# A change to a kernel

A Trainium2 kernel in raw Bass. Each change is traced through the code before it is run; then its result is given, and at the end why.

## The inputs

From the reference program:

~~~python
D_MODEL = 1024
BATCH = 1
SEQ = 256
DEPTH = 2
N_HEADS = 16
HEAD_DIM = D_MODEL // N_HEADS
ROPE_THETA = 10000.0
NORM_EPS = 1e-6
PLE_DIM = 256
N_MIXERS = 2
N_MOBA_LAYERS = (DEPTH + 1) // 2
N_NSA_LAYERS = DEPTH // 2
NEG_INF = -1e30
FORCE_SCORE = 1e30
MOBA_BLOCK = 256
MOBA_TOPK = 3
MOBA_Q_CHUNK = 16
MOBA_IN = 4 * D_MODEL
NSA_KV_GROUPS = 4
NSA_HEADS_PER_GROUP = N_HEADS // NSA_KV_GROUPS
NSA_KV_DIM = NSA_KV_GROUPS * HEAD_DIM
NSA_N_BRANCH = 3
CMP_LEN = 32
CMP_STRIDE = 16
CMP_HIDDEN = 4 * HEAD_DIM
SEL_BLOCK = 64
SEL_TOPN = 16
WINDOW = 512
NSA_Q_CHUNK = 64
NSA_IN = D_MODEL + 2 * NSA_N_BRANCH * NSA_KV_DIM + NSA_N_BRANCH * N_HEADS + D_MODEL
DEPTH_2 = 1
CHUNK = 64
MIX_WIDTH = D_MODEL
LRU_WIDTH = MIX_WIDTH // 2
LRU_BLOCKS = 8
LRU_BLOCK = LRU_WIDTH // LRU_BLOCKS
CONV_WIDTH = 4
LRU_C = 8.0
ATT_WIDTH = MIX_WIDTH - LRU_WIDTH
ATT_HEADS = 8
ATT_HEAD_DIM = ATT_WIDTH // ATT_HEADS
LEFT_CHUNKS = 8
BAND_CHUNKS = LEFT_CHUNKS + 1
REL_CLIP = 128
MEM_LEN = 256
def setup_inputs(seed=0):
    out = dict(first_inputs(seed))
    for name, value in second_inputs(seed + 1).items():
        if name != "x":
            out[name + "_2"] = value
    return out
def setup_inputs(seed=0):
    import zlib
    import numpy as np
    out = dict(_drawn_inputs(seed))
    spreads = {}
    factors = {'norm_gain': 6.655,
     'moba_q_gain': 8.0,
     'moba_k_gain': 8.0,
     'nsa_q_gain': 8.0,
     'nsa_k_gain': 8.0,
     'ple_gate_gain': 64.0,
     'gate_a_b_2': 64.0,
     'gate_x_b_2': 64.0,
     'norm_grp_a_2': 30.632,
     'norm_grp_b_2': 32.336,
     'norm_cross_2': 8.0,
     'norm_mem_2': 8.0,
     'norm_ffn_2': 28.376,
     'norm_final_2': 7.966,
     'norm_mix_2': 8.0,
     'conv_b_2': 8.0,
     'expert_u_2': 2.77}
    for name, (base, spread) in spreads.items():
        noise = np.random.default_rng([zlib.crc32(name.encode()), seed]).standard_normal(out[name].shape)
        drawn = base * np.exp(spread * noise) if base else spread * noise
        out[name] = __import__('jax').numpy.asarray(drawn.astype(out[name].dtype))
    for name, factor in factors.items():
        out[name] = (out[name] * factor).astype(out[name].dtype)
    return out
~~~

## The kernel

This version passes the check below. Parts that the changes do not touch are left out, as marked.

~~~python
import numpy as np
import concourse.bass as bass
from concourse import mybir
from contextlib import ExitStack
FP32 = mybir.dt.float32
F32R = mybir.dt.float32r
U32 = mybir.dt.uint32
ALU = mybir.AluOpType
ACT = mybir.ActivationFunctionType
AX = mybir.AxisListType
P = 128
T = 256
TT = T // P
D = 1024
KT = D // P
CW = 512
HEADS, HD = 16, 64
GROUPS = 4
EPS = 1e-6
NEG = -1e30
UC = CW // 2
UNIT = KT * UC
RING = 4
NCMP, CMP_LEN, CMP_STRIDE = 15, 32, 16
N_KEYS = 128
PH = 8
XRING = 3
XBODY = 6
NL = 2 + XBODY * 16
NA = N_KEYS - NL
# ... lines 31 to 50 left out
    at, out = 0, {}
# ... lines 52 to 62 left out
def build(nc, x_d, mem_d, keep_d, tab_d, sml_d, frt_d, final_d, w_d, sk_d, ex_d, out_d):
    ctx = ExitStack()
    with ctx:
        def sb(name, shape, dt=FP32):
            return ctx.enter_context(nc.sbuf_tensor(name, shape, dt))
        def sem(name):
            return ctx.enter_context(nc.semaphore(name))
        arena = sb("arena", [P, N_KEYS * T])
        raw = sb("raw", [P, 2, UNIT])
        whi = sb("whi", [P, 2, UNIT], F32R)
        wlo = sb("wlo", [P, 2, UNIT], F32R)
# ... lines 74 to 79 left out
        ghi = sb("ghi", [P, 2, T], F32R)
        glo = sb("glo", [P, 2, T], F32R)
# ... lines 82 to 85 left out
        xslots = [raw[:, 0, :], raw[:, 1, :], xw[:, :]]
# ... lines 87 to 92 left out
        S = arena[:, base + 14336:base + 16384]
        at_tab = base + 16384
        tab = arena[:, at_tab:at_tab + NTAB]
        sml = arena[:, at_tab + NTAB:at_tab + NTAB + NSML]
        frt = arena[:, at_tab + NTAB + NSML:at_tab + NTAB + NSML + NFRT]
# ... lines 98 to 108 left out
        half_of = tb("half")
# ... lines 110 to 118 left out
        ss, var, root, rinv, tmp = (sc8[:, 16 * i:16 * i + 16] for i in range(5))
# ... lines 120 to 125 left out
        sp = arena[:, at_tab + NTAB + NSML + NFRT:at_tab + NTAB + NSML + NFRT + 24].rearrange("p (a b) -> p a b", b=4)
# ... lines 127 to 130 left out
        bank = [ctx.enter_context(nc.psum_tensor(f"bank{i}", [P, 512], FP32)) for i in range(8)]
        w_loaded = [sem(f"w_loaded{i}") for i in range(RING)]
        x_loaded, tab_loaded, frt_loaded, mem_loaded = sem("x_loaded"), sem("tab_loaded"), sem("frt_loaded"), sem("mem_loaded")
        sk_loaded, final_loaded = sem("sk_loaded"), sem("final_loaded")
        hi_ready, lo_ready = sem("hi_ready"), sem("lo_ready")
        hThi_ready = sem("hThi_ready")
        hTlo_pool, hTlo_dve = sem("hTlo_pool"), sem("hTlo_dve")
        uhi_ready, ulo_ready, vhi_ready, vlo_ready, ghi_ready, glo_ready = (
            sem(n) for n in ("uhi_ready", "ulo_ready", "vhi_ready", "vlo_ready", "ghi_ready", "glo_ready"))
        iota_ready = sem("iota_ready")
        hotA, hotG, hotB, x_kept = sem("hotA"), sem("hotG"), sem("hotB"), sem("x_kept")
        ex_loaded = [sem(f"ex_loaded{i}") for i in range(XRING)]
        proj_done, takenA, takenV = sem("proj_done"), sem("takenA"), sem("takenV")
        rows_ready, tr_done, tr_taken = sem("rows_ready"), sem("tr_done"), sem("tr_taken")
        ss_ready, var_ready, root_ready = sem("ss_ready"), sem("var_ready"), sem("root_ready")
        scale_ready = sem("scale_ready")
        s_done, m_ready, p_ready, pt_done, pt_ready, o_done, o_taken = (
            sem(n) for n in ("s_done", "m_ready", "p_ready", "pt_done", "pt_ready", "o_done", "o_taken"))
        ple_done, ple_taken = sem("ple_done"), sem("ple_taken")
        z_ready, gl_done, gl_exp = sem("z_ready"), sem("gl_done"), sem("gl_exp")
        hid_gelu, hidT_done, hidT_ready, cmp_done = (sem(n) for n in ("hid_gelu", "hidT_done", "hidT_ready", "cmp_done"))
        cmp_ready = sem("cmp_ready")
        sq_ready, roped, turn_loaded = sem("sq_ready"), sem("roped"), sem("turn_loaded")
        dup_done, dup_taken = sem("dup_done"), sem("dup_taken")
        lam_a, lam_v, xc_ready, ri_done, ri_exp, u_ready, t_ready, y_ready = (
# ... lines 156 to 161 stand in the diff
        wm_taken = sem("wm_taken")
        a_done, a_gelu, g_ready, v_done = sem("a_done"), sem("a_gelu"), sem("g_ready"), sem("v_done")
        out_ready, out_stored = sem("out_ready"), sem("out_stored")
        vchain, achain = sem("vchain"), sem("achain")
        block = ctx.enter_context(nc.Block())
        odd_moba = [rows[:, b // 4, 256 * (b % 4):256 * (b % 4) + T] for b in range(8)]
# ... lines 168 to 200 left out
        vmix = arena[:, base + 11264:base + 12288].rearrange("p (t n) -> p t n", t=TT)
# ... lines 202 to 298 left out
        def tr_rows(src, out, gain):
            for t in range(TT):
                for h in range(2):
                    yield dict(blocks=[src[:, t, P * (4 * h + b):P * (4 * h + b) + P] for b in range(4)],
                               at=(slice(None), slice(4 * h, 4 * h + 4), slice(P * t, P * t + P)),
                               out=out[:, 4 * h:4 * h + 4, P * t:P * t + P],
                               gain=None if gain is None else sm(gain)[:, 4 * h:4 * h + 4], rows=t + 1)
# ... lines 306 to 352 left out
              ("sel0", list(tr_sel(0)), 1),
              ("sel1", list(tr_sel(1)), 1)]
        NAMES = [n for n, _, _ in TR]
        def tr_base(name):
            i = NAMES.index(name)
            return sum(len(g) for _, g, _ in TR[:i]), sum(r for _, _, r in TR[:i])
# ... lines 359 to 365 stand in the diff
            sp_.dma_start(x, x_d).then_inc(x_loaded, 16)
            sp_.dma_start(keep[:, :], keep_d).then_inc(tab_loaded, 16)
            sp_.dma_start(sml, sml_d).then_inc(tab_loaded, 16)
            def load(u):
                if u >= RING:
                    if u - RING in SPLIT_UNITS:
                        sp_.wait_ge(lo_ready, split_before(u - RING) + 1)
                    else:
                        sp_.wait_ge(proj_done, u - RING + 1)
                sp_.dma_start(slots[u % RING], w_d[2 * ORDER[u // 2] + u % 2]).then_inc(w_loaded[u % RING], 16)
            for u in range(RING):
                load(u)
            sp_.dma_start(tab, tab_d).then_inc(turn_loaded, 16)
            for u in range(RING, 2 * NCHUNK):
                if u == RING + 4:
                    sp_.dma_start(frt, frt_d).then_inc(frt_loaded, 16)
                if u == 2 * first_of("mem_k"):
                    sp_.wait_ge(tr_done, tr_all("grp"))
                    sp_.wait_ge(y_ready, 1)
                    sp_.dma_start(OR, mem_d).then_inc(mem_loaded, 16)
                if u == 2 * first_of("query"):
                    sp_.wait_ge(o_done, FIRST_JOB[3] + len(PHASES[3]))
                    sp_.dma_start(subk.rearrange("p b n -> p (b n)"), sk_d).then_inc(sk_loaded, 16)
                load(u)
            for i in range(NA):
                if i < 2:
                    sp_.wait_ge(lo_ready, len(SPLIT_UNITS) - 3)
                elif i < 4:
                    sp_.wait_ge(lo_ready, len(SPLIT_UNITS) - 2)
# ... lines 395 to 421 stand in the diff
            with engine.Fori(0, (T // 4 - 4) // 12) as g:
# ... lines 423 to 434 stand in the diff
            def transposes(name):
                groups, signals = tr_base(name)
                for i, g in enumerate(TR[NAMES.index(name)][1]):
                    n = groups + i
                    pe.wait_ge(rows_ready, signals + g["rows"])
                    if n >= 2:
                        pe.wait_ge(tr_taken, n - 1)
                    for b, src in enumerate(g["blocks"]):
                        last = nc.tensor.transpose(bank[4 + n % 2][:, P * b:P * b + P], src, ident)
                    last.then_inc(tr_done, 1)
            def products(out, hi_pairs, lo_pairs, lo_wait):
                for k, (lhs, rhs) in enumerate(hi_pairs):
                    mm(out, lhs, rhs, start=(k == 0), stop=False)
                lo_wait()
                for k, (lhs, rhs) in enumerate(lo_pairs):
                    last = mm(out, lhs, rhs, start=False, stop=(k == len(lo_pairs) - 1))
                return last
            def project(c, between=None):
# ... lines 453 to 457 left out
                for half in range(2):
                    u = 2 * c + half
                    if half == 1 and between is not None:
                        between()
                    pe.wait_ge(hi_ready, split_before(u) + 1)
                    wh, wl = (w[:, half, :].rearrange("p (k n) -> p k n", k=KT) for w in (whi, wlo))
# ... lines 464 to 466 left out
                    for i, j in order:
# ... lines 468 to 470 left out
                        if i == 2 and stage[0] is not None:
# ... lines 472 to 474 left out
                        for k in range(KT):
                            first, final = i == 0 and k == 0, i == 2 and k == KT - 1
                            if c in ACROSS:
                                last = mm(bank[2 * (c % 2) + half][:, T * j:T * j + T], w[:, k, P * j:P * j + P],
                                          h[:, k, :], start=first, stop=final)
                            else:
                                last = mm(bank[2 * (c % 2) + j][:, UC * half:UC * half + UC],
                                          h[:, k, P * j:P * j + P], w[:, k, :], start=first, stop=final)
                    last.then_inc(proj_done, 1)
            stage = [None]
            def project_all(name):
                for c in range(first_of(name), first_of(name) + RUN.count(name)):
# ... lines 487 to 490 left out
            def ple(layer):
                if layer == 0:
                    pe.wait_ge(frt_loaded, 16)
                for half in range(2):
# ... lines 495 to 644 left out
            for q in range(5):
                if q < 4:
                    project(first_of("query") + q)
                if q > 0:
                    pe.wait_ge(takenA, taken_before(first_of("query") + q, "A"))
                    for t in range(TT):
# ... lines 651 to 653 left out
                        for b in range(4 * q - 4, 4 * q):
                            last = mm(bank[6 + n % 2][:, P * (b % 4):P * (b % 4) + P], QP[:, b, P * t:P * t + P],
                                      subk[:, b, :], start=True, stop=True)
                        last.then_inc(sc_done, 1)
            for t in range(TT):
                for h in range(2):
                    last = mm(bank[2 * t + h][:, :], ident, x[:, t, CW * h:CW * h + CW], start=True, stop=False,
                              skip_group_check=True)
            last.then_inc(x_kept, 1)
            for i in range(NA):
                pe.wait_ge(auhi_ready, i + 1)
# ... lines 665 to 668 left out
                h, l = (w[i % 4].rearrange("p (k n) -> p k n", k=KT) for w in (ahi, alo))
                products(bank[6 + i % 2][:, 0:T], [(h[:, k, :], t[:, k, :]) for k in range(KT) for t in (hThi, hTlo)],
                         [(l[:, k, :], hThi[:, k, :]) for k in range(KT)],
                         lambda: pe.wait_ge(aulo_ready, i + 1)).then_inc(aa_done, 1)
# ... lines 673 to 675 left out
            pe.wait_ge(aa_gelu, NA)
            pe.wait_ge(tr_taken, tr_all("sel1"))
            def w_group(r, b, ge, at):
                ge(hotA, 1)
                ge(hotG, 1)
                ge(hotB, 1)
                ge(wt_taken, 8 - 2)
                ge(wm_taken, -2)
                for j in range(4):
                    last = mm(wbank[b][:, P * j:P * j + P], onehot[:, r, 0, j, :], onehot[:, r, 1, j, :],
                              start=True, stop=True)
                last.then_inc(wt_done, 1)
            w_groups(pe, w_group)
            def act_tile(j):
                h, l = (w[:, j % 2, 0:D].rearrange("p (k n) -> p k n", k=KT) for w in (whi, wlo))
# ... lines 691 to 720 stand in the diff
            before = {2 * first_of(chunk) + (2 if first_of(chunk) else 1): stage for stage, chunk in SPLIT.items()}
            for s, u in enumerate(SPLIT_UNITS):
                if u in before:
                    n0 = parts_before(before[u])
                    for i, g in enumerate(TR[NAMES.index(before[u])][1][:2]):
                        pool.wait_ge(hThi_ready, n0 + i + 1)
                        G.tensor_tensor(hTlo[g["at"]], hT[g["at"]], hThi[g["at"]], ALU.subtract).then_inc(hTlo_pool, 1)
                pool.wait_ge(hi_ready, s + 1)
                G.tensor_tensor(wlo[:, u % 2, :], slots[u % RING], whi[:, u % 2, :], ALU.subtract).then_inc(lo_ready, 1)
            def gate_rows(r, gate):
# ... lines 731 to 736 stand in the diff
            pool.wait_ge(tr_taken, tr_all("sel1"))
            def w_group(r, b, ge, at):
                ge(hot_ready, 1)
                gate_rows(r, gates[:, r, at(0), 0:3] if isinstance(at(0), int)
                          else gates[:, r, at(0), 0:3].rearrange("p g j -> p (g j)"))
            w_groups(pool, w_group)
        @block.scalar
        def _(act):
            A = nc.scalar.activation
            count = [0, 0, 0]
            def step(ins):
                count[0] += 1
                ins.then_inc(achain, 1)
                act.wait_ge(achain, count[0])
            def roots(n):
                count[1] += 1
                act.wait_ge(var_ready, count[1])
                A(root[:, 0:n], var[:, 0:n], ACT.Sqrt).then_inc(root_ready, 1)
            def squares(src, width, parts=1, scratch=S):
                for t in range(TT):
                    for q in range(parts):
                        last = A(scratch[:, 0:width], src[:, t, width * q:width * q + width], ACT.Square,
                                 accum_out=ss[:, parts * t + q:parts * t + q + 1])
                        if not (t == TT - 1 and q == parts - 1):
                            step(last)
                last.then_inc(ss_ready, 1)
            def split():
                if count[2] == len(SPLIT_UNITS):
                    return
                u = SPLIT_UNITS[count[2]]
                count[2] += 1
                act.wait_ge(w_loaded[u % RING], 16 * (u // RING + 1))
                if count[2] > 2:
                    act.wait_ge(proj_done, SPLIT_UNITS[count[2] - 3] + 1)
                A(whi[:, u % 2, :], slots[u % RING], ACT.Copy).then_inc(hi_ready, 1)
# ... lines 772 to 774 left out
            def take(c, func=ACT.Copy, scale=1.0, split_first=True):
                if c not in ACROSS and split_first:
                    split_on(c)
                for j, dst in enumerate(destinations(c)):
# ... lines 779 to 782 left out
                    if c in ROPED:
# ... lines 784 to 786 left out
                        A(sq[n % 2][:, j, 0:ROPE_COLS[n]], src[:, 0:ROPE_COLS[n]], ACT.Square,
# ... lines 788 to 806 left out
            def attention(phase):
                jobs, n0 = PHASES[phase], FIRST_JOB[phase]
                for i in range(len(jobs) + 2):
                    if phase == 1:
                        last_gates(i)
                    if i < len(jobs):
# ... lines 813 to 816 left out
                        A(Psb[n % 3][:, 0:j["nk"]], Msb[n % 2][:, 0:j["nk"]], ACT.Exp, bias=mx[:, n % 4:n % 4 + 1],
                          scale=-1.0, accum_out=sum_of(j)).then_inc(p_ready, 1)
                    if i >= 2:
# ... lines 820 to 823 left out
                        A(PTsb[n % 2][:, 0:j["nk"] // P, :],
                          bank[4 + n % 2][:, 0:j["nk"]].rearrange("p (b q) -> p b q", q=P), ACT.Copy).then_inc(pt_ready, 1)
# ... lines 826 to 865 left out
            for v in range(2):
                act.wait_ge(hidT_done, v + 1)
                A(hidT[v], bank[6 + v][:, 0:256], ACT.Copy).then_inc(hidT_ready, 1)
# ... lines 869 to 873 left out
            A(S[:, 0:HD], bank[6][:, 256:256 + HD], ACT.Square, accum_out=ss[:, 0:1]).then_inc(sq_ready, 1)
# ... lines 875 to 908 left out
            for j in range(2):
                last = A(high2[j], lb[:, 2 * j:2 * j + 2, :], ACT.Sqrt)
# ... lines 911 to 913 left out
            act.wait_ge(y_ready, 1)
            squares(OR, 512, 2)
            roots(4)
            split_on(first_of("mix_out"))
            act.wait_ge(mem_loaded, 16)
            squares(OR, D)
            roots(2)
            split_on(first_of("mix_out") + 1)
            act.wait_ge(takenV, taken_before(first_of("mem_k"), "V"))
            squares(x, D, scratch=QT.rearrange("p b t -> p (b t)"))
            roots(2)
# ... lines 925 to 931 left out
            squares(x, D)
            roots(2)
            for q in range(5):
                if q < 4:
                    take(first_of("query") + q)
                if q > 0:
                    for t in range(TT):
                        n = 2 * (q - 1) + t
                        act.wait_ge(sc_done, n + 1)
                        A(SCR[:, t, 4 * q - 4:4 * q, :], bank[6 + n % 2][:, :].rearrange("p (b n) -> p b n", b=4),
                          ACT.Copy).then_inc(wt_taken, 1)
            def ahead_hi(i):
                act.wait_ge(aex_loaded[i % 4], 16 * (i // 4 + 1))
                if i < 4:
                    act.wait_ge(proj_done, 2 * NCHUNK - 1 + i // 2)
                else:
                    act.wait_ge(aa_done, i - 3)
                A(ahi[i % 4], aslots[i % 4], ACT.Copy).then_inc(auhi_ready, 1)
            for i in range(4):
                ahead_hi(i)
# ... lines 952 to 959 stand in the diff
            W4 = arena[:, 0:T * NL].rearrange("p (n g r t) -> p r g t n", g=T // 16, r=4, t=4)
            gates = idxT[:, 2, :].rearrange("p (g r j) -> p r g j", r=4, j=4)
            act.wait_ge(tr_taken, tr_all("sel1"))
            def gate_row(r, gate):
                A(onehot[:, r, 0, 3, :], onehot[:, r, 0, 3, :], ACT.Copy, scale=gate).then_inc(hotG, 1)
            def w_out(b, to):
                A(to, wbank[b][:, :].rearrange("p (t n) -> p t n", t=4)[:, :, 0:NL], ACT.Copy).then_inc(wt_taken, 1)
            def w_group(r, b, ge, at):
                ge(hot_ready, 1)
                if isinstance(at(0), int):
                    gate_row(r, gates[:, r, at(0), 3:4])
                    if r > 0:
                        ge(wt_done, 0)
                        w_out((b - 1) % 3, W4[:, r - 1, at(1)])
                else:
                    gate_row(r, gates[:, r, at(0), 3:4].rearrange("p g j -> p (g j)"))
                    ge(wt_done, 0)
                    w_out((b - 1) % 3, W4[:, (r - 1) % 4, at(1)].rearrange("p g t n -> p (g t) n"))
            w_groups(act, w_group)
# ... lines 979 to 1017 stand in the diff
            count = [0, 0]
            def step(ins):
                count[0] += 1
                ins.then_inc(vchain, 1)
                dve.wait_ge(vchain, count[0])
            def rsqrt(n, inv):
                count[1] += 1
                V.tensor_scalar(var[:, 0:n], ss[:, 0:n], inv, EPS, ALU.mult, ALU.add).then_inc(var_ready, 1)
                dve.wait_ge(root_ready, count[1])
                step(V.reciprocal(rinv[:, 0:n], root[:, 0:n]))
                step(V.tensor_tensor(tmp[:, 0:n], rinv[:, 0:n], rinv[:, 0:n], ALU.mult))
                step(V.tensor_tensor(tmp[:, 0:n], tmp[:, 0:n], var[:, 0:n], ALU.mult))
                step(V.tensor_scalar(tmp[:, 0:n], tmp[:, 0:n], -0.5, 1.5, ALU.mult, ALU.add))
                step(V.tensor_tensor(rinv[:, 0:n], rinv[:, 0:n], tmp[:, 0:n], ALU.mult))
            squared = [0]
            def row_norm(src, dst, width, parts, signal=rows_ready):
                squared[0] += 1
                dve.wait_ge(ss_ready, squared[0])
                rsqrt(TT * parts, 1.0 / width)
                for t in range(TT):
                    for q in range(parts):
                        at = slice(width * q, width * q + width)
                        last = V.tensor_scalar(dst[:, t, at], src[:, t, at], rinv[:, parts * t + q:parts * t + q + 1],
                                               None, ALU.mult)
                    last.then_inc(signal, 1)
            def row_scale(factor):
                squared[0] += 1
                dve.wait_ge(ss_ready, squared[0])
                rsqrt(TT, 1.0 / D)
                V.tensor_copy(x_scale, rinv[:, 0:TT])
                V.tensor_scalar(x_scale2, rinv[:, 0:TT], factor, None, ALU.mult).then_inc(scale_ready, 1)
            def take_transposed(name):
                n0 = tr_base(name)[0]
                for i, g in enumerate(TR[NAMES.index(name)][1]):
# ... lines 1052 to 1060 left out
                    elif g["gain"] is None:
# ... lines 1062 to 1067 left out
                        V.tensor_copy(hThi[g["at"]], hT[g["at"]]).then_inc(hThi_ready, 1)
                dve.wait_ge(tr_taken, tr_all(name))
                if name in SPLIT:
                    dve.wait_ge(hThi_ready, parts_all(name))
                    for g in TR[NAMES.index(name)][1][2:]:
                        V.tensor_tensor(hTlo[g["at"]], hT[g["at"]], hThi[g["at"]], ALU.subtract).then_inc(hTlo_dve, 1)
            def inverse_root(k, y):
                step(V.tensor_scalar(var[:, 0:k], ss[:, 0:k], 1.0 / HD, EPS, ALU.mult, ALU.add))
                step(V.tensor_scalar(root[:, 0:k].bitcast(U32), var[:, 0:k].bitcast(U32), 1, None, ALU.logical_shift_right))
# ... lines 1077 to 1118 left out
            def attention(phase):
# ... lines 1120 to 1131 left out
                for i in range(len(jobs) + 4):
# ... lines 1133 to 1142 left out
                    if second and second[1] is not None:
                        j, gates, factor, total, o, weighted = second
                        dve.wait_ge(vchain, count[0])
                        issue(V.tensor_tensor(factor, factor, gates, ALU.mult))
                    if i < len(jobs):
# ... lines 1148 to 1152 left out
                        V.tensor_tensor_reduce(out=Msb[n % 2][:, 0:j["nk"]], in0=bank[6 + n % 2][:, 0:j["nk"]],
                                               in1=j["mask"], scale=-j["scale"], scalar=1e29 * j["scale"],
                                               op0=ALU.add, op1=ALU.min, accum_out=mx[:, c:c + 1]).then_inc(m_ready, 1)
                    if first or second or third:
                        dve.wait_ge(vchain, count[0])
# ... lines 1158 to 1170 left out
                dve.wait_ge(vchain, count[0])
# ... lines 1172 to 1178 left out
            def add_to_x(name):
                for i in range(2):
                    c = first_of(name) + i
                    for t in range(TT):
                        dve.wait_ge(proj_done, 2 * c + 2)
                        at = slice(CW * i, CW * i + CW)
                        V.tensor_tensor(x[:, t, at], x[:, t, at], bank[2 * (c % 2) + t][:, :], ALU.add).then_inc(takenV, 1)
                dve.wait_ge(takenV, taken_before(first_of(name) + 2, "V"))
            def ple(layer):
                c0 = first_of(f"ple{layer}")
                for half in range(2):
                    for t in range(TT):
                        dve.wait_ge(ple_done, 4 * layer + 2 * half + t + 1)
                        dve.wait_ge(takenA, taken_before(c0 + half, "A") + t + 1)
# ... lines 1193 to 1195 left out
                        V.scalar_tensor_tensor(x[:, t, at], g, 0.5, x[:, t, at], ALU.mult, ALU.add).then_inc(ple_taken, 1)
# ... lines 1197 to 1206 left out
            V.tensor_scalar(sp[:, 2, :], sp[:, 1, :], 1.0, None, ALU.add).then_inc(lam_v, 1)
# ... lines 1208 to 1244 left out
            def blocks(n):
# ... lines 1246 to 1248 left out
                for b in range(2):
# ... lines 1250 to 1252 left out
                    V.tensor_tensor(FT[v][lo, :, 32 * g:32 * g + NCMP], src,
                                    pe_tab[lo, :].unsqueeze(2).to_broadcast([HD, 16, NCMP]), ALU.add).then_inc(dup_taken, 1)
# ... lines 1255 to 1340 left out
            dve.sem_inc(y_ready, 1)
# ... lines 1342 to 1376 left out
            for t in range(TT):
# ... lines 1378 to 1380 left out
                for a0, na, nb, at in ((0, 1, 16, 0), (1, 3, 8, 16), (4, 4, 4, 40), (8, 8, 1, 56)):
                    last = V.tensor_tensor(cand[:, :, at:at + na * nb].rearrange("p h (a b) -> p h a b", a=na),
                                           vv[:, :, 0, a0:a0 + na].unsqueeze(3).to_broadcast([P, PH, na, nb]),
                                           vv[:, :, 1, 0:nb].unsqueeze(2).to_broadcast([P, PH, na, nb]), ALU.add)
# ... lines 1385 to 1387 left out
                V.tensor_tensor(E, TS, TS[:, :, 0:1].to_broadcast([P, PH, 16]), ALU.subtract).then_inc(top_ready, 1)
# ... lines 1389 to 1394 left out
                step(V.scalar_tensor_tensor(KPS, POSf, -47.0, KPS, ALU.add, ALU.max))
                step(V.scalar_tensor_tensor(KPS, K2, -5.0, KPS, ALU.add, ALU.max))
                step(V.tensor_scalar(K1, KPS, 1.0, -1.0, ALU.max, ALU.add))
                step(V.tensor_scalar(KPS, K1, 8.0, 8.0, ALU.mult, ALU.add))
                V.tensor_scalar(K2, K1, 4.0, 24.0, ALU.mult, ALU.add)
                step(V.scalar_tensor_tensor(KPS, K1, 16.0, KPS, ALU.mult, ALU.min))
                step(V.tensor_tensor(KPS, K2, KPS, ALU.min))
                step(V.scalar_tensor_tensor(KPS, K1, 48.0, KPS, ALU.add, ALU.min))
                step(V.tensor_tensor(K2, POSf, KPS, ALU.subtract))
                if t == 1:
                    dve.wait_ge(tr_done, tr_all("sel0"))
                for s, kk in enumerate((K1, K2)):
# ... lines 1407 to 1410 left out
                    step(V.tensor_reduce(SEL[:, s, :], sel, AX.X, ALU.add))
                dve.wait_ge(g_exp, t + 1)
                step(V.tensor_reduce(ss[:, 0:8], E, AX.X, ALU.add))
                step(V.reciprocal(rinv[:, 0:8], ss[:, 0:8]))
                V.tensor_tensor(SEL[:, 2, :].rearrange("p (h n) -> p h n", h=PH), E,
                                rinv[:, 0:8].unsqueeze(2).to_broadcast([P, PH, 16]), ALU.mult).then_inc(rows_ready, 1)
# ... lines 1417 to 1419 left out
            take_transposed("sel1")
            V.tensor_copy(iota_ps, tb("iota", KEEP, keep)).then_inc(iota_ready, 1)
            iota4 = iota_ps.unsqueeze(1).to_broadcast([P, 4, P])
            def hot_rows(r, i1, i2):
                for s, index, ready in ((0, i1, hot_ready), (1, i2, hotB)):
                    V.tensor_tensor(onehot[:, r, s], iota4, index.unsqueeze(2).to_broadcast([P, 4, P]),
                                    ALU.is_equal).then_inc(ready, 1)
            idx4 = idxT.rearrange("p s (g r j) -> p s r g j", r=4, j=4)
            dve.wait_ge(aulo_ready, NA)
            dve.wait_ge(aa_gelu, NA)
            dve.wait_ge(iota_ready, 1)
            WA4 = arena[:, T * NL:T * N_KEYS].rearrange("p (n g r t) -> p r g t n", g=T // 16, r=4, t=4)
            def weigh_ahead(b, at):
                V.tensor_tensor(at, wbank[b][:, :].rearrange("p (t n) -> p t n", t=4)[:, :, NL:N_KEYS], at,
                                ALU.mult).then_inc(wm_taken, 1)
            def w_group(r, b, ge, at):
                ge(wt_done, -3)
                if isinstance(at(0), int):
                    hot_rows(r, idx4[:, 0, r, at(0)], idx4[:, 1, r, at(0)])
                    if r > 2:
                        ge(wt_taken, 8 - 2)
                        weigh_ahead(b, WA4[:, r - 3, at(3)])
                else:
                    hot_rows(r, *(idx4[:, s, r, at(0)].rearrange("p g j -> p (g j)") for s in range(2)))
                    ge(wt_taken, 8 - 2)
                    weigh_ahead(b, WA4[:, (r - 3) % 4, at(3)].rearrange("p g t n -> p (g t) n"))
            w_groups(dve, w_group)
            for n in range(T // 4 - 3, T // 4):
# ... lines 1448 to 1491 stand in the diff
        to, at = (kept, KEEP[name]) if name in KEEP else (tab, TAB[name])
        to[:, at[0]:at[1]] = np.asarray(a, np.float32).reshape(P, -1)
    put("ident", np.eye(P))
    half = HD // 2
    freq = (np.float32(10000.0) ** (-np.arange(half, dtype=np.float32) / np.float32(half))).astype(np.float32)
    def turn(pos):
# ... lines 1498 to 1519 left out
    put("half", np.stack([np.arange(P) < HD, np.arange(P) >= HD], 1))
    put("iota16", np.tile(np.arange(16), (P, 1)))
    return tab, kept
def kernel(**inputs):
# ... lines 1524 to 1528 left out
    def chunk(w):
        return w.reshape(KT, P, CW).transpose(1, 0, 2).reshape(P, KT * CW)
    def chunks(w):
        return [chunk(w[:, i:i + CW]) for i in range(0, w.shape[1], CW)]
    nsa = f["nsa_w_in"][0]
    nsa = np.concatenate([nsa[:, :D].reshape(D, 2, 2, 4, HD).transpose(0, 1, 3, 2, 4).reshape(D, D), nsa[:, D:]], 1)
# ... lines 1535 to 1539 left out
    stream = np.stack([u for c, w in enumerate(stream) for u in
# ... lines 1541 to 1588 left out
~~~

## The check

Each version is built for the chip and then run in the instruction-level simulator with its race detector on. The run must end, and the outputs must be finite and agree with the reference within bounds. A version can fail by a data race, a semaphore race, a deadlock, NaN or inf, wrong values, a read of memory that it has not written, or a refusal by the build. The simulator fills memory that was never written with NaN and refuses most reads of bytes that still belong to an earlier tile.

## Change 1, to the kernel above

~~~diff
--- before.py
+++ after.py
@@ -156,6 +156,7 @@
             sem(n) for n in ("lam_a", "lam_v", "xc_ready", "ri_done", "ri_exp", "u_ready", "t_ready", "y_ready"))
         bias_ready, ix_ready, a_ready = sem("bias_ready"), sem("ix_ready"), sem("a_ready")
         sc_done, top_ready, g_exp = sem("sc_done"), sem("top_ready"), sem("g_exp")
+        half_done, half_out = sem("half_done"), sem("half_out")
         hot_ready, wt_done, wt_taken = sem("hot_ready"), sem("wt_done"), sem("wt_taken")
         aex_loaded = [sem(f"aex_loaded{i}") for i in range(4)]
         auhi_ready, aulo_ready, aa_done, aa_gelu = (sem(n) for n in ("auhi_ready", "aulo_ready", "aa_done", "aa_gelu"))
@@ -359,7 +360,19 @@
         def tr_all(name):
             return tr_base(name)[0] + len(TR[NAMES.index(name)][1])
         final = arena[:, 0:D]
+        yout = arena[:, D:D + TT * D].rearrange("p (t n) -> p t n", t=TT)
+        ysq = arena[:, 3 * D:3 * D + CW]
         aslots, ahi, alo = ([w[:, i // 2, D * (i % 2):D * (i % 2) + D] for i in range(4)] for w in (raw, whi, wlo))
+        head = [(NA + k, tile, part) for k, (tile, part) in
+                enumerate(sorted(((q // 2, q % 2) for q in range(4)), key=lambda tp: (2 * tp[0] + tp[1] - NA) % 4))]
+        def ex_slot(i):
+            return (i - 2) % XRING
+        def ex_uses(i):
+            return (i - 2) // XRING + 1
+        vslots = [w for i in range(4) for w in [(i % 2, D if i >= 2 else 0)]]
+        def v_at(i):
+            b, at = (i % 2, D) if i < NL else vslots[(i - NL) % 4]
+            return b, slice(at, at + D)
         ahead_act = [arena[:, T * (NL + i):T * (NL + i) + T] for i in range(NA)]
         @block.sync
         def _(sp_):
@@ -395,27 +408,33 @@
                 else:
                     sp_.wait_ge(aulo_ready, i - 3)
                 sp_.dma_start(aslots[i % 4], ex_d[NL + i][:, 0:D]).then_inc(aex_loaded[i % 4], 16)
+            for i, tile, part in head:
+                sp_.wait_ge(aulo_ready, i - 3)
+                sp_.dma_start(aslots[i % 4], ex_d[tile][:, D * part:D * part + D]).then_inc(aex_loaded[i % 4], 16)
             sp_.wait_ge(wt_done, T // 4)
-            for i in range(XRING):
-                sp_.dma_start(xslots[i], ex_d[i]).then_inc(ex_loaded[i], 16)
+            for i in range(2, 2 + XRING):
+                sp_.dma_start(xslots[ex_slot(i)], ex_d[i]).then_inc(ex_loaded[ex_slot(i)], 16)
             ex_rounds = ex_d[2:NL].rearrange("(g j) p n -> j g p n", j=XBODY)
-            for i in range(XRING, 2 + XBODY):
-                sp_.wait_ge(vlo_ready, i - XRING + 1)
-                sp_.dma_start(xslots[i % XRING], ex_d[i]).then_inc(ex_loaded[i % XRING], 16)
+            for i in range(2 + XRING, 2 + XBODY):
+                sp_.wait_ge(vlo_ready, i - XRING - 1)
+                sp_.dma_start(xslots[ex_slot(i)], ex_d[i]).then_inc(ex_loaded[ex_slot(i)], 16)
             with sp_.Fori(1, (NL - 2) // XBODY) as g:
                 for j in range(XBODY):
-                    sp_.wait_ge(vlo_ready, g * XBODY + (2 + j - XRING + 1))
-                    sp_.dma_start(xslots[(2 + j) % XRING], ex_rounds[j, bass.ds(g, 1)].rearrange("o p n -> (o p) n"))\
-                       .then_inc(ex_loaded[(2 + j) % XRING], 16)
+                    sp_.wait_ge(vlo_ready, g * XBODY + (2 + j - XRING - 1))
+                    sp_.dma_start(xslots[ex_slot(2 + j)], ex_rounds[j, bass.ds(g, 1)].rearrange("o p n -> (o p) n"))\
+                       .then_inc(ex_loaded[ex_slot(2 + j)], 16)
             for i in range(NL, N_KEYS):
-                sp_.wait_ge(vlo_ready, i - XRING + 1)
-                sp_.dma_start(xslots[i % XRING][:, D:2 * D], ex_d[i][:, D:2 * D]).then_inc(ex_loaded[i % XRING], 16)
+                sp_.wait_ge(vlo_ready, i - XRING - 1)
+                sp_.dma_start(xslots[ex_slot(i)][:, D:2 * D], ex_d[i][:, D:2 * D]).then_inc(ex_loaded[ex_slot(i)], 16)
             sp_.wait_ge(a_done, NL)
             sp_.wait_ge(g_ready, NL)
             sp_.dma_start(final, final_d).then_inc(final_loaded, 16)
-            sp_.wait_ge(out_ready, 1)
-            sp_.dma_start(out_d, x).then_inc(out_stored, 16)
-            sp_.wait_ge(out_stored, 16)
+            for t in range(TT):
+                for h in range(2):
+                    sp_.wait_ge(out_ready, 2 * t + h + 1)
+                    at = slice(CW * h, CW * h + CW)
+                    sp_.dma_start(out_d[:, t, at], yout[:, t, at]).then_inc(out_stored, 16)
+            sp_.wait_ge(out_stored, 64)
         def w_groups(engine, group):
             for n in range(4):
                 group(n % 4, n % 3, lambda s_, k: engine.wait_ge(s_, n + k) if n + k > 0 else None, lambda back: (n - back) // 4)
@@ -423,12 +442,12 @@
                 for i in range(12):
                     group(i % 4, (i + 1) % 3, lambda s_, k: engine.wait_ge(s_, g * 12 + (4 + i + k)),
                           lambda back: bass.ds(g * 3 + (4 + i - back) // 4, 1))
-        def expert_loop(engine, iteration, with_round=False):
+        def expert_loop(engine, iteration):
             for i in range(2 + XBODY):
-                iteration(i, lambda s_, n, by=XBODY: engine.wait_ge(s_, n) if n > 0 else None)
+                iteration(i, lambda s_, n, by=XBODY: engine.wait_ge(s_, n) if n > 0 else None, None)
             with engine.Fori(1, (NL - 2) // XBODY) as g:
                 for i in range(2, 2 + XBODY):
-                    iteration(i, lambda s_, n, by=XBODY: engine.wait_ge(s_, g * by + n), *((g,) if with_round else ()))
+                    iteration(i, lambda s_, n, by=XBODY: engine.wait_ge(s_, g * by + n), g)
         @block.tensor
         def _(pe):
             mm = nc.tensor.matmul
@@ -691,30 +710,42 @@
                 return (bank[4 + j % 2][:, 0:T],
                         [(h[:, k, :], t[:, k, :]) for k in range(KT) for t in (hThi, hTlo)],
                         [(l[:, k, :], hThi[:, k, :]) for k in range(KT)])
-            def out_tile(j, final):
+            def out_part(j, t, final):
+                b, half = v_at(j)
+                for h in range(2):
+                    at = slice(half.start + CW * h, half.start + CW * h + CW)
+                    tok = slice(P * t, P * t + P)
+                    for i, (g, w) in enumerate(((ghi, whi), (ghi, wlo), (glo, whi))):
+                        last = mm(bank[2 * t + h][:, :], g[:, j % 2, tok], w[:, b, at], start=False,
+                                  stop=(final and i == 2), skip_group_check=True)
+                return last
+            def out_tile(j):
                 for t in range(TT):
-                    for h in range(2):
-                        at = slice(D + CW * h, D + CW * h + CW)
-                        tok = slice(P * t, P * t + P)
-                        for i, (g, w) in enumerate(((ghi, whi), (ghi, wlo), (glo, whi))):
-                            last = mm(bank[2 * t + h][:, :], g[:, j % 2, tok], w[:, j % 2, at], start=False,
-                                      stop=(final and i == 2), skip_group_check=True)
+                    last = out_part(j, t, False)
                 last.then_inc(v_done, 1)
-            def iteration(i, ge):
-                ge(uhi_ready, i + 1)
+            def iteration(i, ge, g):
+                ge(uhi_ready, i - 1)
                 ge(a_gelu, i - 1)
-                products(*act_tile(i), lambda: ge(ulo_ready, i + 1)).then_inc(a_done, 1)
+                products(*act_tile(i), lambda: ge(ulo_ready, i - 1)).then_inc(a_done, 1)
                 if i > 0:
-                    ge(vlo_ready, i)
+                    ge(vlo_ready, i - 2)
                     ge(glo_ready, i)
-                    out_tile(i - 1, False)
+                    out_tile(i - 1)
+            pe.wait_ge(aulo_ready, NA + 4)
             pe.wait_ge(wt_taken, T // 4 + 8)
             pe.wait_ge(wm_taken, T // 4)
             expert_loop(pe, iteration)
-            for i in range(NL - 1, N_KEYS):
-                pe.wait_ge(vlo_ready, i + 1)
+            for i in range(NL - 1, N_KEYS - 2):
+                pe.wait_ge(vlo_ready, i - 1)
                 pe.wait_ge(glo_ready, i + 1)
-                out_tile(i, i == N_KEYS - 1)
+                out_tile(i)
+            for t in range(TT):
+                for i in (N_KEYS - 2, N_KEYS - 1):
+                    if t == 0:
+                        pe.wait_ge(vlo_ready, i - 1)
+                        pe.wait_ge(glo_ready, i + 1)
+                    last = out_part(i, t, i == N_KEYS - 1)
+                last.then_inc(half_done, 1)
         @block.gpsimd
         def _(pool):
             G = nc.gpsimd
@@ -731,6 +762,9 @@
                 G.tensor_tensor(onehot[:, r, 0, 0:3], onehot[:, r, 0, 0:3], gate.unsqueeze(2).to_broadcast([P, 3, P]),
                                 ALU.mult).then_inc(hotA, 1)
             for i in range(NA):
+                pool.wait_ge(auhi_ready, i + 1)
+                G.tensor_tensor(alo[i % 4], aslots[i % 4], ahi[i % 4], ALU.subtract).then_inc(aulo_ready, 1)
+            for i, tile, part in head:
                 pool.wait_ge(auhi_ready, i + 1)
                 G.tensor_tensor(alo[i % 4], aslots[i % 4], ahi[i % 4], ALU.subtract).then_inc(aulo_ready, 1)
             gates = idxT[:, 2, :].rearrange("p (g r j) -> p r g j", r=4, j=4)
@@ -952,8 +986,7 @@
             for i in range(NA):
                 act.wait_ge(aa_done, i + 1)
                 A(ahead_act[i], bank[6 + i % 2][:, 0:T], ACT.Gelu_apprx_tanh).then_inc(aa_gelu, 1)
-                if i + 4 < NA:
-                    ahead_hi(i + 4)
+                ahead_hi(i + 4)
                 if i in E_AT:
                     act.wait_ge(top_ready, E_AT.index(i) + 1)
                     A(E, E, ACT.Exp).then_inc(g_exp, 1)
@@ -979,39 +1012,55 @@
             act.wait_ge(wt_done, T // 4)
             w_out((T // 4 - 1) % 3, W4[:, 3, T // 16 - 1])
             def hi_u(i):
-                A(whi[:, i % 2, 0:D], xslots[i % XRING][:, 0:D], ACT.Copy).then_inc(uhi_ready, 1)
+                A(whi[:, i % 2, 0:D], xslots[ex_slot(i)][:, 0:D], ACT.Copy).then_inc(uhi_ready, 1)
             def gelu(i):
                 A(gact[:, i % 2, :], bank[4 + i % 2][:, 0:T], ACT.Gelu_apprx_tanh).then_inc(a_gelu, 1)
             def hi_v(i):
-                A(whi[:, i % 2, D:2 * D], xslots[i % XRING][:, D:2 * D], ACT.Copy).then_inc(vhi_ready, 1)
+                b, at = v_at(i)
+                A(whi[:, b, at], xslots[ex_slot(i)][:, D:2 * D], ACT.Copy).then_inc(vhi_ready, 1)
             def hi_g(i):
                 A(ghi[:, i % 2, :], gact[:, i % 2, :], ACT.Copy).then_inc(ghi_ready, 1)
             def loaded(i, ge):
-                ge(ex_loaded[i % XRING], 16 * (i // XRING + 1), by=16 * XBODY // XRING)
-            def finish_tile(i, ge):
+                ge(ex_loaded[ex_slot(i)], 16 * ex_uses(i), by=16 * XBODY // XRING)
+            def finish_tile(i, ge, g):
                 ge(a_done, i + 1)
                 ge(glo_ready, i - 1)
                 gelu(i)
                 ge(v_done, i - 1)
-                hi_v(i)
+                if g is not None or i >= 2:
+                    hi_v(i)
                 ge(g_ready, i + 1)
                 hi_g(i)
-            def iteration(i, ge):
-                loaded(i, ge)
-                ge(a_done, i - 1)
-                hi_u(i)
+            def iteration(i, ge, g):
+                if g is not None or i >= 2:
+                    loaded(i, ge)
+                    ge(a_done, i - 1)
+                    hi_u(i)
                 if i > 0:
-                    finish_tile(i - 1, ge)
+                    finish_tile(i - 1, ge, g)
+            def tail_hi(i):
+                if i < N_KEYS:
+                    act.wait_ge(ex_loaded[ex_slot(i)], 16 * ex_uses(i))
+                    hi_v(i)
             expert_loop(act, iteration)
-            finish_tile(NL - 1, lambda s_, n: act.wait_ge(s_, n))
+            finish_tile(NL - 1, lambda s_, n: act.wait_ge(s_, n), None)
+            tail_hi(NL)
+            tail_hi(NL + 1)
             for i in range(NL, N_KEYS):
-                act.wait_ge(ex_loaded[i % XRING], 16 * (i // XRING + 1))
                 act.wait_ge(v_done, i - 1)
-                hi_v(i)
                 A(ghi[:, i % 2, :], ahead_act[i - NL], ACT.Copy).then_inc(ghi_ready, 1)
-            act.wait_ge(y_ready, 2)
-            squares(x, D)
-            roots(2)
+                tail_hi(i + 2)
+            A(root[:, 2:4], rinv[:, 0:2], ACT.Sqrt)
+            for t in range(TT):
+                act.wait_ge(half_done, t + 1)
+                for h in range(2):
+                    last = A(ysq, bank[2 * t + h][:, :], ACT.Square, accum_out=ss[:, 2 * t + h:2 * t + h + 1])
+                    if h == 0:
+                        step(last)
+                last.then_inc(half_out, 1)
+                count[1] += 1
+                act.wait_ge(var_ready, count[1])
+                A(root[:, t:t + 1], var[:, t:t + 1], ACT.Sqrt).then_inc(root_ready, 1)
         @block.vector
         def _(dve):
             V = nc.vector
@@ -1448,44 +1497,58 @@
                 dve.wait_ge(wt_taken, 8 + n + 1)
                 weigh_ahead(n % 3, WA4[:, n % 4, n // 4])
             Wg = arena[:, :]
-            def finish_tile(i, ge, weights):
+            def lo_v(i):
+                b, at = v_at(i)
+                V.tensor_tensor(wlo[:, b, at], xslots[ex_slot(i)][:, D:2 * D], whi[:, b, at],
+                                ALU.subtract).then_inc(vlo_ready, 1)
+            def finish_tile(i, ge, weights, g=None):
                 ge(a_gelu, i + 1)
                 V.tensor_tensor(gact[:, i % 2, :], gact[:, i % 2, :], weights, ALU.mult).then_inc(g_ready, 1)
-                ge(vhi_ready, i + 1)
-                V.tensor_tensor(wlo[:, i % 2, D:2 * D], xslots[i % XRING][:, D:2 * D], whi[:, i % 2, D:2 * D],
-                                ALU.subtract).then_inc(vlo_ready, 1)
+                if g is not None or i >= 2:
+                    ge(vhi_ready, i - 1)
+                    lo_v(i)
                 ge(ghi_ready, i + 1)
                 V.tensor_tensor(glo[:, i % 2, :], gact[:, i % 2, :], ghi[:, i % 2, :], ALU.subtract).then_inc(glo_ready, 1)
             rounds = arena[:, T:T + (NL - 2) * T].rearrange("p (g i t) -> p i g t", i=XBODY, t=T)
-            def iteration(i, ge, g=None):
-                ge(uhi_ready, i + 1)
-                V.tensor_tensor(wlo[:, i % 2, 0:D], xslots[i % XRING][:, 0:D], whi[:, i % 2, 0:D],
-                                ALU.subtract).then_inc(ulo_ready, 1)
+            def iteration(i, ge, g):
+                if g is not None or i >= 2:
+                    ge(uhi_ready, i - 1)
+                    V.tensor_tensor(wlo[:, i % 2, 0:D], xslots[ex_slot(i)][:, 0:D], whi[:, i % 2, 0:D],
+                                    ALU.subtract).then_inc(ulo_ready, 1)
                 if i > 0:
                     finish_tile(i - 1, ge, Wg[:, T * (i - 1):T * i] if g is None
-                                else rounds[:, i - 2, bass.ds(g, 1)].rearrange("p g t -> p (g t)"))
+                                else rounds[:, i - 2, bass.ds(g, 1)].rearrange("p g t -> p (g t)"), g)
             dve.wait_ge(wt_taken, T // 4 + 8)
-            expert_loop(dve, iteration, with_round=True)
+            expert_loop(dve, iteration)
             finish_tile(NL - 1, lambda s_, n: dve.wait_ge(s_, n), Wg[:, T * (NL - 1):T * NL])
             dve.wait_ge(wm_taken, T // 4)
+            def tail_lo(i):
+                if i < N_KEYS:
+                    dve.wait_ge(vhi_ready, i - 1)
+                    lo_v(i)
+            tail_lo(NL)
+            tail_lo(NL + 1)
             for i in range(NL, N_KEYS):
-                dve.wait_ge(vhi_ready, i + 1)
-                V.tensor_tensor(wlo[:, i % 2, D:2 * D], xslots[i % XRING][:, D:2 * D], whi[:, i % 2, D:2 * D],
-                                ALU.subtract).then_inc(vlo_ready, 1)
                 dve.wait_ge(ghi_ready, i + 1)
                 V.tensor_tensor(glo[:, i % 2, :], ahead_act[i - NL], ghi[:, i % 2, :], ALU.subtract).then_inc(glo_ready, 1)
-            dve.wait_ge(v_done, N_KEYS)
+                tail_lo(i + 2)
+            dve.wait_ge(final_loaded, 16)
             for t in range(TT):
+                one, inv = var[:, t:t + 1], rinv[:, t:t + 1]
+                dve.wait_ge(half_out, t + 1)
+                step(V.tensor_tensor(one, ss[:, 2 * t:2 * t + 1], ss[:, 2 * t + 1:2 * t + 2], ALU.add))
+                V.tensor_scalar(one, one, 1.0 / D, EPS, ALU.mult, ALU.add).then_inc(var_ready, 1)
+                count[1] += 1
+                dve.wait_ge(root_ready, count[1])
+                step(V.reciprocal(inv, root[:, t:t + 1]))
+                step(V.tensor_tensor(tmp[:, 0:1], inv, inv, ALU.mult))
+                step(V.tensor_tensor(tmp[:, 0:1], tmp[:, 0:1], one, ALU.mult))
+                step(V.tensor_scalar(tmp[:, 0:1], tmp[:, 0:1], -0.5, 1.5, ALU.mult, ALU.add))
+                step(V.tensor_tensor(inv, inv, tmp[:, 0:1], ALU.mult))
                 for h in range(2):
-                    last = V.tensor_copy(x[:, t, CW * h:CW * h + CW], bank[2 * t + h][:, :])
-            last.then_inc(y_ready, 1)
-            dve.wait_ge(final_loaded, 16)
-            squared[0] += 1
-            dve.wait_ge(ss_ready, squared[0])
-            rsqrt(TT, 1.0 / D)
-            for t in range(TT):
-                last = V.scalar_tensor_tensor(x[:, t, :], x[:, t, :], rinv[:, t:t + 1], final, ALU.mult, ALU.mult)
-            last.then_inc(out_ready, 1)
+                    at = slice(CW * h, CW * h + CW)
+                    V.scalar_tensor_tensor(yout[:, t, at], bank[2 * t + h][:, :], inv, final[:, at],
+                                           ALU.mult, ALU.mult).then_inc(out_ready, 1)
 def constant_tables():
     tab, kept = np.zeros((P, NTAB), np.float32), np.zeros((P, NKEEP), np.float32)
     def put(name, a):
~~~

### Trace

**Step 1. The hunks.**
- Semaphores `half_done` and `half_out` are added.
- New views: `yout` = arena 1024:3072, `ysq` = arena 3072:3584, `head`, `ex_slot`, `ex_uses`, `v_at`.
- Sync: four head loads into `aslots`, ring loads from tile 2, vlo thresholds lowered by two, the output stored in quarters.
- `expert_loop` always passes g or None.
- PE: thresholds shifted by two, `out_part`, a tail split by t, a new wait `aulo_ready` NA + 4.
- Pool: four more subtracts.
- ACT: `ahead_hi(i + 4)` unguarded, tail changes, per-half squares from PSUM.
- DVE: `lo_v`, tail changes, per-half norm into `yout`.

**Step 2. Head indices.** NL = 98, NA = 30. The key `(2*tile+part-30) % 4` gives q=2→0, q=3→1, q=0→2, q=1→3. So head = (30,1,0), (31,1,1), (32,0,0), (33,0,1). Slot i % 4 is 2, 3, 0, 1; slot 2 is `[:, 1, 0:D]`, slot 0 is `[:, 0, 0:D]`. Tile 1 lands in buffer 1 and tile 0 in buffer 0, u below v, as `act_tile` and `v_at` read them.

**Step 3. Head counts.** ACT's `ahead_hi(30)` waits `aex_loaded[2]` ≥ 16·8; slot 2's uses are 2, 6, …, 30, eight of them. `ahead_hi(33)` waits `aa_done` 30, the last one. Sync's load 33 waits `aulo_ready` 30. Pool makes 34 increments. No cycle appears, and PE's `aulo_ready` NA + 4 covers both halves of both tiles.

**Step 4. Expert ring.** Tile i (i ≥ 2) is use (i-2)//3+1 of slot (i-2)%3, and its u and v counts are i-1.
- Load 5 waits vlo 1, tile 2, same slot 0.
- In the loop at g=1, j=0, tile 8 waits vlo 6+2-4 = 4, tile 5, slot 0.
- At g=15, j=5, the tile is 97.
- Load 98 waits vlo 94, tile 95, slot 0.
- ACT adds 32 per round to `16 * ex_uses(i)`, two uses per slot per six tiles.

All agree.

**Step 5. PE and split buffers.** At i=0 and 1 the uhi thresholds are -1 and 0, which the `n > 0` lambda skips; the data are the head's. At i=2, `ge(vlo_ready, 0)` is skipped for tile 1. With g, i=2 gives 6g for tile 6g+1, correct. ACT's `hi_u(2)` waits `a_done` 1, so tile 0's weights were read; `hi_v(2)` waits `v_done` 1. With g set, `finish_tile(1)` uses `ex_slot(1)` = 2, and (6g-1)%3 = 2. These hold.

**Step 6. Tail.** The v slots are 98→(0,0), 99→(1,0), 100→(0,D), 101→(1,D), 102→(0,0). Tiles 98 and 99 overwrite the u halves of 96 and 97 after `a_done` 98, waited in `finish_tile(97)`. `tail_hi(100)` follows `v_done` 97, tile 96 read; `tail_hi(102)` follows `v_done` 99, tile 98 read. `v_done` now ends at 126; the greatest wait is i-1 = 126 at i=127. PE's last waits are vlo 125 and 126.

**Step 7. The norm.** `half_done` 1 comes after tile 127's matmul into bank 1, and matmuls complete in order. PE then writes banks 2 and 3 while ACT reads 0 and 1. `half_out` follows both squares, the first closed by `step`. DVE reads the bank only after `root_ready`, so no PSUM overlap. Each `scalar_tensor_tensor` has one PSUM tensor, legal. Both `count[1]` advance once per t. The warm-up `A(root[:, 2:4], rinv[:, 0:2], ACT.Sqrt)` reads bytes written by `reciprocal(rinv[:, 0:8], ...)`; DVE rewrites `inv` only after the later `root_ready`. `final`, `yout` and `ysq` cover weights whose readers ended at `g_ready` 98. `out_stored` 64 is four stores of 16.

**Step 8. What else uses raw, whi and wlo in the window where the head now lives?** Between the ahead phase and the expert loop, DVE, Pool, ACT and PE use `onehot`. Its indexing `onehot[:, r, s]` of `[P, 4, P]`, with r < 4 and s < 2, is 4096 elements a partition. Its definition is left out. Can it sit in the arena? `W4` covers 0:T·NL and `WA4` covers T·NL:T·N_KEYS, the whole arena, and both are live during the groups.

Outside the arena the printed sizes are: arena 131072 bytes, raw, whi and wlo 16384 each, ghi and glo 2048 each, 184320 in all. `hThi` and `hTlo`, read through the expert phase, take 2048 fp32 each, `x` the same, `gact` 2048 bytes: 210944 bytes, 206 KiB. The Trainium skill's SBUF page gives about 208 KiB usable. A separate 16 KiB fp32 `onehot` does not fit, so at 4 bytes an element it must share raw, whi or wlo; raw has exactly 4096 columns. The dtype is unseen.

**Step 9. Do the printed waits speak to this?** Just before its first `hot_rows`, DVE has `dve.wait_ge(aulo_ready, NA)`. `aulo_ready` marks the end of Pool's reads of `aslots`, that is raw. DVE touches neither `aslots` nor `alo` in the groups, so the wait guards the bytes of `onehot`. Sync's `sp_.wait_ge(wt_done, T // 4)` before any load into `xslots`, raw included, fits: raw is busy until the last one-hot matmul. The change leaves DVE's threshold at NA = 30 while raw now carries four further users.

**Step 10. That window by hand.** DVE passes at `aulo_ready` 30 and `aa_gelu` 30. ACT issues `ahead_hi(33)` after `aa_gelu` 30 is raised, then Pool subtracts 33, reading raw slot 1. DVE's first three groups wait only `wt_done` at n-3 ≤ 0, skipped, so they write `onehot` at once. Nothing orders those writes after the load of 33, ACT's copy or Pool's subtracts of 30 to 33. Pool's own `gate_rows` follow its subtracts, yet DVE's first writes wait on nothing of Pool's past 30. If the shared buffer is whi or wlo instead, the head's split weights are overwritten.

**Step 11. Forecast.** Counts, ring, tail and norm close. The remaining fault is the unraised `dve.wait_ge(aulo_ready, NA)`: with `onehot` in raw, as size and waits indicate, DVE's writes meet the head's loads and reads unordered, and the detector would report that first. The unseen placement and dtype leave room for a pass. The forecast is a data race.

Verdict before the run: it fails with a data race (chance of passing: 36 in 100).

### Result

The version failed with a data race.

~~~text
RaceCondition: Single-core race (core 0)
WRITE(raw) without proper synchronization with prior op READ(raw) which is Pool instruction #146, but this WRITE is only synchronized with Pool instructions through #143.
Prior Instruction I-8723 :  PL TensorTensor wait:S[auhi_ready]>=33 out=[dt.float32r@wlo_set:[[4096, 128], [1, 1024]]] in=[dt.float32@raw_set:[[4096, 128], [1, 1024]], dt.float32r@whi_set:[[4096, 128], [1, 1024]]] op=AluOpType.subtract  update:S[aulo_ready]++1
Current Instruction I-13517 : DVE TensorTensor wait:S[iota_ready]>=1 out=[dt.float32@raw_set:[[4096, 128], [1, 512]]] in=[dt.float32@bank4_set:[[512, 128], [0, 4], [1, 128]], dt.float32@xw_set:[[2048, 128], [1, 4], [0, 128]]] op=AluOpType.is_equal  update:S[hot_ready]++1
~~~

## Trying a fix

Steps 9 and 10 found it. The prior Pool instruction #146 waits auhi_ready 33, so it is head subtract i = 32; #143 is i = 29, all that `dve.wait_ge(aulo_ready, NA)` covers. The current DVE is_equal writes `onehot` in raw. DVE's threshold must become NA + 4, covering all head users.

~~~diff
--- before.py
+++ after.py
@@ -1475,5 +1475,5 @@
                                     ALU.is_equal).then_inc(ready, 1)
             idx4 = idxT.rearrange("p s (g r j) -> p s r g j", r=4, j=4)
-            dve.wait_ge(aulo_ready, NA)
+            dve.wait_ge(aulo_ready, NA + 4)
             dve.wait_ge(aa_gelu, NA)
             dve.wait_ge(iota_ready, 1)
~~~

The 34th `aulo_ready` follows every head load, ACT copy and Pool subtract, so DVE's first one-hot write comes after all use of raw. Pool reaches 34 without any one-hot group, and ACT's last `ahead_hi` needs only its load and `aa_done` 30, so no cycle appears. PE already waits for 34, and ring and tail counts close. The remaining risk is another use of whi or wlo in the left-out lines, or a fault in the new output tail hidden so far. Chance of passing: 85 in 100.

The patched version passed the check.

The run confirms that with DVE waiting for 34 the check passes; the patched version was not run on a chip. The patch cures the fault: the writes to `onehot` are now ordered after the head's loads, copies and subtracts on the same bytes. It gives up the overlap of DVE's first compares with those four subtracts. Each subtract reads one quarter of `raw`. The first group's compares share their quarter with subtract 32 only, so a wait for 33 would be enough for them, and the second group, which shares its quarter with subtract 33, needs 34. One wait for 34 before all groups is slightly stricter than the bytes require. The printed code shows no other place to mend, and the head loads stay.

## Why change 1 failed

A wait on a counted semaphore covers only the increments up to its threshold; this rests on the code and on what the detector reported. Before the change NA was the whole number of Pool's subtracts on `aulo_ready`, so the same wait let every use of the shared bytes finish first.

A chip could be harmed too, depending on timing (not run). The Trainium skill's overview page has the engines run independently and synchronize only through semaphores, so DVE could overwrite bytes Pool still has to read and spoil the low part of tile 0. The load of i = 33 could likewise land on `onehot` rows.

The trace in hindsight. The forecast was right. Steps 9 and 10 decided it.

Step 8 reached the placement by size, without the left-out definition. Its "206 KiB" total, 210944 bytes, omits `xw`, 2048 columns or 8192 bytes in the message, and counts `x` outside the arena without a printed line. With both counted it would be 219136 bytes, already past the quoted limit, so the list of separate tensors was not right. The conclusion that a separate 16 KiB `onehot` does not fit still holds with only one of the two counted, since 210944 + 16384 is 227328 bytes.

The failing run settles the two open doubts: `onehot` is in `raw`, not `whi` or `wlo`, and is fp32.

To carry over. When a change adds producers to a counted semaphore whose old total other engines wait for, recheck each such wait that protects a reuse of the same buffer, including buffers reached under another name.
